# A change to a kernel

A Trainium2 kernel in raw Bass. Each change is traced through the code before it is run; then its result is given, and at the end why.

## The inputs

From the reference program:

~~~python
D_MODEL = 1024
BATCH = 1
SEQ = 512
DEPTH = 1
GRID_W = 64
PLE_DIM = 256
ATT_HEADS = 8
ATT_KV_HEADS = 2
HEAD_DIM = 128
Q_BLOCK = 128
ROPE_THETA = 10000.0
DN_HEADS = 8
DN_DK = 128
DN_DV = 128
CONV_K = 5
CHUNK = 64
EPS = 1e-6
ATT_W = ATT_HEADS * HEAD_DIM
KV_W = ATT_KV_HEADS * HEAD_DIM
DN_KW = DN_HEADS * DN_DK
DN_VW = DN_HEADS * DN_DV
IN_SIZES = (ATT_W, KV_W, KV_W, ATT_W,
            DN_KW, DN_KW, DN_VW, 2 * DN_HEADS, 2 * DN_HEADS, DN_VW,
            D_MODEL, D_MODEL)
IN_W = ATT_W + 2 * KV_W + ATT_W + 2 * DN_KW + DN_VW + 4 * DN_HEADS + DN_VW + 2 * D_MODEL
CTX_LEN = 256
GLA_HEADS = 4
GLA_DK = 64
GLA_DV = 128
GLA_WIDTH = GLA_HEADS * GLA_DV
GATE_RANK = 16
GATE_NORMALIZER = 16.0
POOL_WINDOWS = (2, 4, 8, 16)
POOL_GROUP = 128
POOL_WIDTH = POOL_GROUP * len(POOL_WINDOWS)
MIX_WIDTH = GLA_WIDTH + POOL_WIDTH
Q_COLS = GLA_HEADS * GLA_DK
K_COLS = GLA_HEADS * GLA_DK
V_COLS = GLA_WIDTH
G_COLS = GLA_WIDTH
A_COLS = 2 * GATE_RANK
OFF_K = Q_COLS
def setup_inputs(seed=0):
    out = dict(first_inputs(seed))
    for name, value in second_inputs(seed + 1).items():
        if name != "x":
            out[name + "_2"] = value
    return out
def setup_inputs(seed=0):
    import zlib
    import numpy as np
    out = dict(_drawn_inputs(seed))
    spreads = {}
    factors = {'q_norm': 7.639,
     'k_norm': 8.0,
     'ple_norm': 3.0,
     'norm1_g_2': 3.633,
     'b_decay_2': 3.991,
     'gla_norm_g_2': 23.201,
     'pool_scale_2': 15.747,
     'dn_norm': 5.037,
     'norm_post': 3.817,
     'norm2_g_2': 8.0}
    for name, (base, spread) in spreads.items():
        noise = np.random.default_rng([zlib.crc32(name.encode()), seed]).standard_normal(out[name].shape)
        drawn = base * np.exp(spread * noise) if base else spread * noise
        out[name] = __import__('jax').numpy.asarray(drawn.astype(out[name].dtype))
    for name, factor in factors.items():
        out[name] = (out[name] * factor).astype(out[name].dtype)
    return out
~~~

## The kernel

This version passes the check below. Parts that the changes do not touch are left out, as marked.

~~~python
from contextlib import ExitStack
import numpy as np
import concourse.bass as bass
from concourse import mybir
F32 = mybir.dt.float32
U32 = mybir.dt.uint32
ALU = mybir.AluOpType
ACT = mybir.ActivationFunctionType
AXX = mybir.AxisListType.X
P = 128
SEQ, DM = 512, 1024
NT = SEQ // P
KC = DM // P
EPS = 1e-6
HD = 128
NH, NKV = 8, 2
# ... lines 17 to 21 left out
NTC = CTX // P
CH2 = 64
H2, DK2, DV2 = 4, 64, 128
# ... lines 25 to 30 stand in the diff
WC = 256
NW = 2
LEVELS = 7
C_ID, C_ONE, C_LE, C_GE = 0, 128, 256, 384
C_LV = 512
C_BLE = C_LV + 2 * LEVELS * P
# ... lines 37 to 43 stand in the diff
    i = np.arange(P)
    p, f = i[:, None], i[None, :]
    c = np.zeros((P, C_N), np.float32)
# ... lines 47 to 58 left out
    c[:, C_BGT:C_BGT + P] = same & (p > f)
    c[:, C_BLT:C_BLT + P] = same & (p < f)
    c[:, C_EPS] = EPS
# ... lines 62 to 67 stand in the diff
    ang = np.concatenate([(t // GRID_W).astype(np.float32)[:, None] * inv,
                          (t % GRID_W).astype(np.float32)[:, None] * inv], axis=1)
    rope = np.stack([np.cos(ang), np.sin(ang)], axis=1).astype(np.float32)
# ... lines 71 to 84 left out
class Lane:
    def __init__(self, eng, chain):
        self.eng, self.chain = eng, chain
        self.raised, self.followed = {}, {}
        self.i, self.per, self.at = None, {}, None
    def value(self, table, sem):
        n = table[sem]
        if self.i is None or not self.per.get((id(table), sem), 0):
            return n
        return self.i * self.per[(id(table), sem)] + n
    def did(self, ins, sem=None, also=()):
        sem = self.chain if sem is None else sem
        ins.then_inc(sem, 1)
        self.raised[sem] = self.raised.get(sem, 0) + 1
        self.eng.wait_ge(sem, self.value(self.raised, sem))
        for s in also:
            self.raise_(s)
    def raise_(self, sem, n=1):
        self.raised[sem] = self.raised.get(sem, 0) + n
        self.eng.sem_inc(sem, n)
    def need(self, sem, n=1):
        self.followed[sem] = self.followed.get(sem, 0) + n
        self.eng.wait_ge(sem, self.value(self.followed, sem))
    def enter(self, i, raised, followed):
        self.i = i
        self.per = {}
        for s, n in raised.items():
            self.raised.setdefault(s, 0)
            self.per[(id(self.raised), s)] = n
        for s, n in followed.items():
            self.followed.setdefault(s, 0)
            self.per[(id(self.followed), s)] = n
        self.at = (dict(self.raised), dict(self.followed))
    def leave(self, turns):
        for table, before in ((self.raised, self.at[0]), (self.followed, self.at[1])):
            for s in table:
                per = self.per.get((id(table), s), 0)
                assert table[s] - before.get(s, 0) == per, (s, table[s] - before.get(s, 0), per)
                table[s] = before.get(s, 0) + turns * per
        self.i, self.per = None, {}
def build(nc, a, out, dumps):
    ctx = ExitStack()
    with ctx:
# ... lines 128 to 131 left out
        const = sb("const", C_N)
        ident = const[:, C_ID:C_ID + P]
        ones = const[:, C_ONE:C_ONE + P]
# ... lines 135 to 144 left out
        mod = sb("mod", 48, 2)
# ... lines 146 to 148 left out
        gain = sb("gain", 3 * KC)
        gpar = sb("gpar", 3, 16)
        kcol = sb("kcol", 2, 4)
        ARENA = 44100
        arena = sb("arena", ARENA)
        top = [0]
        def at(off, *shape):
            n = int(np.prod(shape))
            assert off + n <= ARENA, (off, n)
            top[0] = off + n
            v = arena[:, off:off + n]
            if len(shape) == 1:
                return v
            names = "abcde"[:len(shape)]
            return v.rearrange(f"p ({' '.join(names)}) -> p {' '.join(names)}",
                               **{k: s for k, s in zip(names[1:], shape[1:])})
        K = 256
        hT = at(0, KC, SEQ)
        mixT = at(16 * K, KC, SEQ)
        B = 32 * K
# ... lines 169 to 185 left out
        vtok = at(B + 48 * K, NT, NH, HD)
        oacc = at(B + 64 * K, NT, NH, HD)
        state = at(B + 80 * K, 2, NH, HD)
        gbuf = at(top[0], 8, NT, 16)
# ... lines 190 to 207 left out
        xn = at(B + 16 * K, NT, DM)
# ... lines 209 to 236 left out
        kb = at(8 * K, 2, 2, SEQ)
        sprev = at(16 * K, 2, 2, 8, P)
        scm = at(G, 4, SEQ)
# ... lines 240 to 272 stand in the diff
        for k in range(NW):
            s["ld_w", k] = sem(f"ld_w{k}")
        for k in range(2):
            s["ld_win", k] = sem(f"ld_win{k}")
            s["ld_wout", k] = sem(f"ld_wout{k}")
# ... lines 278 to 309 left out
            stream(("wo2", b), a["w_out_2"][0], b * WC, WC)
        def slot_view(n):
            _, _, kc, m = weights[n]
# ... lines 313 to 318 stand in the diff
        def tile_of(d, st):
            return st if d == 0 else NT - 1 - st
        def hcols(d, hg):
            return slice(d * 8 + hg * 4, d * 8 + hg * 4 + 4)
        def spread(v, n=P):
            return v.unsqueeze(2).broadcast_to([P, v.shape[1], n])
        def over(v, m):
            return v.unsqueeze(1).broadcast_to([P, m, v.shape[1]])
        def by4(v):
            return v.rearrange("p (h n) -> p h n", h=4)
# ... lines 329 to 345 left out
        def _(sp):
            issued = [0]
            def load(dst, src, name):
                sp.dma_start(dst, src).then_inc(s[name], 16)
            def stream_to(key):
                while True:
                    n = issued[0]
                    k, src, _, _ = weights[n]
                    if n >= NW:
                        sp.wait_ge(s["w_used"], n - NW + 1)
                    sp.dma_start(slot_view(n), src).then_inc(s["ld_w", n % NW], 16)
# ... lines 357 to 359 left out
            def rows(dst, row, src, n):
                sp.dma_start(dst[row:row + n, :], src.rearrange("(r n) -> r n", n=P)).then_inc(s["ld_vecs"], 16)
# ... lines 362 to 381 left out
            sp.wait_ge(s["phase"], 4 * 3)
# ... lines 383 to 388 left out
            sp.wait_ge(s["phase"], 4 * 4)
# ... lines 390 to 394 left out
            for g in range(2):
                sp.dma_start(pm[:, g, :, :], a["c_pool"][:, g, :, :]).then_inc(s["ld_pm", g], 16)
            stream_to(("p2", 1))
            for g in range(2, 4):
                sp.wait_ge(s["pool_used"], g - 1)
                sp.dma_start(pm[:, g % 2, :, :], a["c_pool"][:, g, :, :]).then_inc(s["ld_pm", g % 2], 16)
            stream_to(("wo2", 3))
            sp.wait_ge(s["phase"], 4 * 6)
# ... lines 403 to 418 stand in the diff
            for name, ap in dumps:
                sp.dma_start(name, ap).then_inc(s["ld_out"], 16)
            sp.wait_ge(s["ld_out"], 16 * (NT + len(dumps)))
        @block.tensor
        def _(pe):
# ... lines 424 to 427 left out
            mm, tr = nc.tensor.matmul, nc.tensor.transpose
            def bank(r):
                n = jobs[r]
                if n >= 4:
                    pe.wait_ge(s["free_" + r], n - 3)
                jobs[r] += 1
                return banks[r][:, n % 4, :]
# ... lines 435 to 440 left out
            def used(n=1):
                for _ in range(n):
                    pe.drain().then_inc(s["w_used"], 1)
# ... lines 444 to 446 left out
            def product(o, pairs):
                for n, (l, r) in enumerate(pairs):
                    m = mm(o, l, r, start=(n == 0), stop=(n == len(pairs) - 1))
                return m
# ... lines 451 to 463 left out
            pe.wait_ge(s["ld_const"], 16)
            pe.wait_ge(s["ld_vecs"], 160)
# ... lines 466 to 488 left out
            for i in range(NH * NT + 1):
                h, t = divmod(i, NT)
                if i < NH * NT:
                    o = bank("s")
                    mm(o, qkT[:, h, t * P:(t + 1) * P], qkT[:, NH + h // (NH // NKV), :], start=True,
                       stop=True).then_inc(s["full_s"], 1)
                if i >= 1:
# ... lines 496 to 499 left out
                    if t == NT - 1:
# ... lines 501 to 503 left out
                        product(o, [(atok[:, k, kv:kv + HD], pT[:, h % 2, k, :]) for k in range(NT)])\
                            .then_inc(s["full_v"], 1)
# ... lines 506 to 524 left out
            m.then_inc(s["full_v"], 1)
            for j in range(24 + 1):
# ... lines 527 to 532 left out
                if j > 16:
                    pe.wait_ge(s["silu_ready"], j)
                    turn("s", [cst[:, (j - 1) % 2, t * P:(t + 1) * P] for t in range(NT)])
            for j in range(16 + 2):
                if j < 16:
                    L.need(s["sq_ready"])
                    o = bank("s")
                    mm(o, ones, cst[:, j % 2, :], start=True, stop=True).then_inc(s["full_s"], 1)
                if j >= 2 + 8:
                    pe.wait_ge(s["norm_ready"], j - 1)
# ... lines 543 to 545 left out
            def ada_slot():
# ... lines 547 to 553 left out
                m.then_inc(s["full_s"], 1)
                used()
                ada[0] += 1
            for n, (st, hg) in enumerate(PAIRS):
# ... lines 558 to 589 left out
                for d in range(2):
                    L.need(s["kbe_ready", d])
                    L.need(s["tt_ready", d])
# ... lines 593 to 599 stand in the diff
                    four("v", lambda h: [(g[C_TT][:, h, :], g[C_VB][:, h, :])] +
                         ([(g[C_Z][:, h, :], state[:, d, hg * 4 + h, :])] if st else []))
                for d in range(2):
# ... lines 603 to 635 left out
            pe.wait_ge(s["ld_p"], 16)
# ... lines 637 to 703 left out
            for g in range(4 + 1):
                if g < 4:
                    pe.wait_ge(s["ld_pm", g % 2], 16 * (g // 2 + 1))
                    o = bank("v")
                    product(o, [(p2[:, k, g * P:(g + 1) * P], pm[:, g % 2, k, :]) for k in range(NT)])\
                        .then_inc(s["full_v"], 1)
                    pe.drain().then_inc(s["pool_used"], 1)
                if g >= 1:
                    L.need(s["mT_ready"])
                    o = bank("s")
                    mm(o, wpool[:, g - 1, :], pmT[:, (g - 1) % 2, :], start=True, stop=True)\
                        .then_inc(s["full_s"], 1)
            phase(5)
            L.need(s["a2_ready"], 4)
            for t in range(NT + NTC):
# ... lines 719 to 724 left out
                m.then_inc(s["full_s"], 1)
            L.need(s["la_ready"], NT + NTC)
            for d in range(2):
                for m2 in range(2):
# ... lines 729 to 732 left out
                    m.then_inc(s["full_s"], 1)
# ... lines 734 to 736 left out
                    m.then_inc(s["full_s"], 1)
            for t in range(NT + NTC):
# ... lines 739 to 742 left out
                m.then_inc(s["full_s"], 1)
            L.need(s["kst_ready"], NT + NTC)
            L.need(s["k2_ready"])
            for n in range(12):
                for d in range(2):
# ... lines 748 to 753 left out
                    m.then_inc(s["full_v"], 1)
            L.need(s["qb_ready"], 4)
            L.need(s["sprev_ready"])
            for h in range(H2):
                m2, hp = h // 2, slice((h % 2) * 64, (h % 2) * 64 + 64)
                for d in range(2):
# ... lines 760 to 763 left out
                    m.then_inc(s["full_v"], 1)
# ... lines 765 to 775 left out
                m.then_inc(s["full_s"], 1)
                L.need(s["sq2_ready"])
                o = bank("s")
                mm(o, ones, eb[:, h % 2, :], start=True, stop=True).then_inc(s["full_s"], 1)
            L.need(s["cat_ready"], 8)
            for c0 in (0, 4):
# ... lines 782 to 785 left out
                m.then_inc(s["full_v"], 1)
# ... lines 787 to 797 left out
            pe.wait_ge(s["ld_wrt"], 32)
            for t in range(NT):
                token_tile("v", wrt, t, h3T, 0, 36)
            for c0 in (0, 4):
                o = bank("v")
                for c in range(4):
# ... lines 804 to 812 stand in the diff
                    nv[0] += 1
                    pe.wait_ge(s["free_v"], i * VJ + (v0 + k - 3))
                    return psv[:, (v0 + k) % 4, :]
                def sbank():
                    k = ns[0]
# ... lines 818 to 837 stand in the diff
            L = Lane(act, s["chain_s"])
            seen = [0]
            A = nc.scalar.activation
            def full():
                L.need(s["full_s"])
                seen[0] += 1
                return pss[:, (seen[0] - 1) % 4, :]
# ... lines 845 to 853 left out
            def phase(n):
                act.sem_inc(s["phase"])
# ... lines 856 to 871 left out
            for i in range(NH * NT):
                L.need(s["negmax_ready"])
                b = full()
                if i >= 2:
                    act.wait_ge(s["pT_ready"], i - 1)
# ... lines 877 to 879 left out
            def gate(tmp, func):
                n = ntmp[0]
                ntmp[0] += 1
                if n >= 2:
                    act.wait_ge(s["tmp_used"], n - 1)
# ... lines 885 to 890 left out
            act.wait_ge(s["ld_gpar"], 32)
# ... lines 892 to 905 left out
            for j in range(16 + 3):
# ... lines 907 to 909 left out
                if 1 <= j <= 16:
                    n = j - 1
                    if n >= 2:
                        act.wait_ge(s["norm_ready"], n - 1)
# ... lines 914 to 925 left out
            for n, (st, hg) in enumerate(PAIRS):
                for d in range(2):
                    g = grp[d]
# ... lines 929 to 935 stand in the diff
                for d in range(2):
                    g = grp[d]
                    L.need(s["x_ready", d])
# ... lines 939 to 980 left out
            for t in range(NT + NTC):
                b = full()
                if t >= 2:
                    act.wait_ge(s["la_ready"], t - 1)
# ... lines 985 to 988 left out
            for n in range(4):
                d, m2 = divmod(n, 2)
                b = full()
                if n >= 2:
                    act.wait_ge(s["qb_ready"], n - 1)
# ... lines 994 to 1003 left out
            for h in range(H2):
                b = full()
                if h >= 2:
                    act.wait_ge(s["o2_ready"], h - 1)
# ... lines 1008 to 1013 left out
            for t in range(NT):
                L.need(s["lg_ready"])
                L.did(A(rtr[:, 7, 0:4], lg[:, 0:4], ACT.Exp, bias=rtr[:, 8, 0:1], accum_out=rtr[:, 8, 1:2]),
                      s["lexp_ready"])
# ... lines 1018 to 1030 stand in the diff
            L = Lane(pool, s["chain_p"])
            TT = nc.gpsimd.tensor_tensor
            def phase(n):
                pool.sem_inc(s["phase"])
# ... lines 1035 to 1038 left out
            for n, (st, hg) in enumerate(PAIRS):
                H4 = slice(hg * 4, hg * 4 + 4)
                for d in range(2):
# ... lines 1042 to 1049 stand in the diff
                    g = grp[d]
                    L.need(s["l_ready", d])
                    for k in range(2):
                        lv = const[:, C_LV + (d * LEVELS + k) * P:C_LV + (d * LEVELS + k + 1) * P]
                        L.did(TT(g[C_C0 + k], g[C_D1], over(lv, 4), ALU.mult), s["c_ready", d])
                for k in range(2, LEVELS):
                    for d in range(2):
# ... lines 1057 to 1061 left out
                        lv = const[:, C_LV + (d * LEVELS + k) * P:C_LV + (d * LEVELS + k + 1) * P]
                        L.did(TT(g[C_C0 + k % 2], g[C_D1], over(lv, 4), ALU.mult), s["c_ready", d])
                        if k == 2:
# ... lines 1065 to 1071 stand in the diff
                            L.need(s["e_ready", d])
                            L.need(s["glast_ready", d])
                            L.did(TT(g[C_E], g[C_E], qT[:, H4, t * P:(t + 1) * P], ALU.mult), s["qg_ready", d])
                for d in range(2):
                    L.need(s["zz_ready", d], 2)
            phase(3)
# ... lines 1078 to 1083 stand in the diff
            seen = [0]
            V = nc.vector
            def full():
                L.need(s["full_v"])
                seen[0] += 1
                return psv[:, (seen[0] - 1) % 4, :]
            def phase(n):
                dve.sem_inc(s["phase"])
# ... lines 1092 to 1095 left out
                L.did(V.tensor_scalar(v, v, 1.0 / n, EPS, ALU.mult, ALU.add), s["rs_in"])
                L.need(s["rs_out"])
                L.did(V.reciprocal(v, v))
            def mul(o, x, y, *sig):
                L.did(V.tensor_tensor(o, x, y, ALU.mult), *sig)
            def add(o, x, y, *sig):
                L.did(V.tensor_tensor(o, x, y, ALU.add), *sig)
# ... lines 1103 to 1113 left out
            for t in range(NT):
                if t == 0:
                    dve.wait_ge(s["ld_x"], 64)
# ... lines 1117 to 1125 left out
                L.did(V.tensor_copy(gb[:, t, :], b[:, 0:32]), s["free_v"])
            dve.wait_ge(s["ld_rope"], 16)
            dve.wait_ge(s["ld_qkn"], 32)
            for t in range(NT):
                dve.wait_ge(s["atok_ready"], 17 + t)
# ... lines 1131 to 1147 left out
            for i in range(NH * NT + 1):
                if i < NH * NT:
                    dve.wait_ge(s["full_s"], S_ATT + i + 1)
# ... lines 1151 to 1153 left out
                if i >= 1:
# ... lines 1155 to 1161 left out
                    if h >= 2 and t == 0:
                        dve.wait_ge(s["oT_ready"], h - 1)
                    L.did(V.tensor_copy(pT[:, h % 2, :, t * P:(t + 1) * P], by4(b)), s["pT_ready"], [s["free_v"]])
                    if t == NT - 1:
                        b = full()
                        L.did(V.tensor_copy(oT[:, h, :], b), s["oT_ready"], [s["free_v"]])
# ... lines 1168 to 1179 left out
            dve.wait_ge(s["ld_gpar"], 32)
# ... lines 1181 to 1188 left out
            L.did(V.tensor_copy(gz[1], b[:, 0:64].rearrange("p (t n) -> p t n", t=NT)), s["gG_ready"],
                  [s["free_v"]])
            L.need(s["ga_ready"])
            mul(gz[4], gz[3], gz[2])
            for j in range(24):
                b = full()
                if j >= 2:
                    dve.wait_ge(s["silu_ready"], j - 1)
# ... lines 1197 to 1205 left out
            for j in range(16):
# ... lines 1207 to 1209 left out
                v = qT[:, j, :] if j < 8 else kT[:, j - 8, :]
                mul(v, v, r, s["norm_ready"])
            phase(2)
# ... lines 1213 to 1219 stand in the diff
                    L.did(V.tensor_scalar(g[C_D1], x, 0.0, None, ALU.max))
                    L.did(V.tensor_scalar(x, x, 0.0, None, ALU.min), s["x_ready", d])
                for d in range(2):
                    g, t = grp[d], tile_of(d, st)
                    L.need(s["d1_ready", d])
                    b = full()
                    mul(g[C_D1], by4(b), g[C_D1], s["free_v"])
# ... lines 1227 to 1233 stand in the diff
                    g = grp[d]
                    L.need(s["c_ready", d])
                    b = full()
                    L.did(V.tensor_tensor(g[C_T], over(ident, 4), g[C_C0], ALU.subtract))
                    L.did(V.tensor_tensor(g[C_TT], over(ident, 4), by4(b), ALU.subtract), s["tt_ready", d],
                          [s["free_v"], s["t_ready", d]])
# ... lines 1240 to 1246 left out
                        L.did(V.tensor_tensor(g[C_TT], g[C_TT], by4(b), ALU.subtract), s["tt_ready", d],
                              [s["free_v"]] * (2 if k < LEVELS - 1 else 1))
                for d in range(2):
                    b = full()
                    L.did(V.tensor_copy(grp[d][C_VN], by4(b)), s["vn_ready", d], [s["free_v"]])
# ... lines 1252 to 1256 left out
                        L.did(V.tensor_copy(o, by4(b)), s["free_v"])
# ... lines 1258 to 1302 left out
            dve.wait_ge(s["ld_rows"], 32)
            dve.wait_ge(s["ld_res"], 64)
# ... lines 1305 to 1308 left out
                    L.did(V.tensor_copy(x1T[:, c0:c0 + 4, t * P:(t + 1) * P], by4(b)), s["x1T_ready"],
                          [s["free_v"]])
# ... lines 1311 to 1340 left out
                    L.did(V.tensor_copy(v2[:, t, b2 * 256:(b2 + 1) * 256], b[:, 0:256]), s["free_v"])
# ... lines 1342 to 1344 left out
                    L.did(V.tensor_copy(a2T[0:RANK, d, c0:c0 + n], b[0:RANK, 0:n]), s["a2_ready"], [s["free_v"]])
# ... lines 1346 to 1348 left out
                    L.did(V.tensor_copy(p2[:, t, b2 * 256:(b2 + 1) * 256], b[:, 0:256]), s["p2_ready"],
                          [s["free_v"]])
            for g in range(4):
                b = full()
                if g >= 2:
                    dve.wait_ge(s["cat_ready"], g - 1)
                L.did(V.tensor_copy(pmT[:, g % 2, :], b), s["mT_ready"], [s["free_v"]])
# ... lines 1356 to 1359 left out
                L.did(V.scalar_tensor_tensor(y, z, -1.0, z, ALU.mult, ALU.max), s["absz_ready"])
# ... lines 1361 to 1401 left out
                L.did(V.tensor_copy(gtrow[:, c0:c0 + 512], b), s["free_v"])
# ... lines 1403 to 1417 left out
            iota = const[:, C_IOTA:C_IOTA + NE]
            R = [rtr[:, k, :] for k in range(10)]
            L.did(V.memset(R[0][:, 0:8], -1e30))
            for t in range(NT):
                b = full()
                L.did(V.tensor_copy(lg, b[:, 0:36]), s["free_v"])
# ... lines 1424 to 1438 left out
                L.did(V.tensor_tensor(R[8][:, 2:3], R[1][:, 9:10], R[1][:, 8:9], ALU.subtract), s["lg_ready"])
                L.need(s["lexp_ready"])
                L.did(V.tensor_scalar(R[8][:, 3:4], R[8][:, 2:3], 1.0, None, ALU.add))
# ... lines 1442 to 1476 stand in the diff
                squares(x3[:, t, :], ss[:, t:t + 1], jr)
            inv_root(ss[:, 0:NT], DM)
            dve.wait_ge(s["ld_rowf"], 16)
# ... lines 1480 to 1496 left out
~~~

## The check

Each version is built for the chip and then run in the instruction-level simulator with its race detector on. The run must end, and the outputs must be finite and agree with the reference within bounds. A version can fail by a data race, a semaphore race, a deadlock, NaN or inf, wrong values, a read of memory that it has not written, or a refusal by the build. The simulator fills memory that was never written with NaN and refuses most reads of bytes that still belong to an earlier tile.

## Change 1, to the kernel above

~~~diff
--- before.py
+++ after.py
@@ -25,6 +25,10 @@
 RANK = 16
 WINDOWS = (2, 4, 8, 16)
 NE, NG, EPG, DE = 32, 4, 8, 256
+CAP = 64
+ROUNDS = SEQ // CAP
+SLOTS = ROUNDS * NE * CAP
+XPT = 4
 O_AQ, O_AK, O_AV, O_AZ = 0, 1024, 1280, 1536
 O_DQ, O_DB, O_DZ, O_GA, O_GD = 2560, 5632, 5664, 6688, 7712
 O2_Q, O2_K, O2_V, O2_G, O2_A, O2_P = 0, 256, 512, 1024, 1536, 1568
@@ -37,7 +41,9 @@
 C_BGE, C_BGT, C_BLT = C_BLE + P, C_BLE + 2 * P, C_BLE + 3 * P
 C_EPS = C_BLE + 4 * P
 C_IOTA = C_EPS + 4
-C_N = C_IOTA + 32
+C_TOK = C_IOTA + 32
+C_LT = C_TOK + NT
+C_N = C_LT + P
 V_PRE, V_DN, V_N1, V_N2, V_GLA, V_PS, V_BADA, V_C, V_CC = 0, 8, 9, 17, 25, 26, 30, 78, 86
 V_N = 94
 def shape_constants():
@@ -62,6 +68,8 @@
     c[:, C_EPS + 1] = HD * EPS
     c[:, C_EPS + 2] = 1.0
     c[:, C_IOTA:C_IOTA + 32] = np.arange(32)
+    c[:, C_TOK:C_TOK + NT] = p + P * np.arange(NT)
+    c[:, C_LT:C_LT + P] = p < f
     nf = HD // 4
     inv = (np.float32(ROPE_THETA) ** (-np.arange(nf, dtype=np.float32) / np.float32(nf))).astype(np.float32)
     t = np.arange(SEQ)
@@ -240,33 +248,59 @@
         x3 = x1
         yacc = xn
         h3T = h2T
-        hid = at(16 * K, 2, 2, SEQ)
-        sil = at(24 * K, 4, SEQ)
         rowf = at(B, DM)
         rowg = at(B + 4 * K, DM)
         wrt = at(B + 8 * K, KC, 36)
-        gcol = at(B + 12 * K, 2, NT)
+        xg = at(16 * K, 2, DM)
+        xe = at(24 * K, 2, KC, CAP)
+        sil = at(28 * K, 2, 2 * CAP)
+        hid = at(29 * K, 2, 2 * CAP)
+        yb = at(0, 2, DM)
         win = at(B + 48 * K, 2, KC, 2 * DE)
         wout = at(top[0], 2, 2, DM)
-        gates = at(top[0], NT, NE)
         rtr = at(top[0], 10, NE)
         lg = at(top[0], 36)
         jr = at(top[0], DM)
+        pick = at(top[0], NT, 2, NE)
+        picked = at(top[0], NT, NE)
+        place = at(top[0], NT, NE)
+        ewt = at(top[0], NT, 2)
+        eid = at(top[0], NT, 2)
+        slot_f = at(top[0], NT, 2)
+        slot_u = at(top[0], 2 * NT).bitcast(U32)
+        tmax = at(top[0], 16)
+        turns_u = at(top[0], 2).bitcast(U32)
+        table = at(top[0], 2, CAP)
+        index = at(top[0], ROUNDS * NE + 4).bitcast(U32)
+        icol = at(top[0], 2).bitcast(U32)
+        zero = at(top[0], P)
+        ygat = at(top[0], 2, NT, DM)
+        back_f = at(top[0], ROUNDS, 2 * NT)
+        back_u = at(top[0], ROUNDS, 2 * NT).bitcast(U32)
+        bcol = at(top[0], 2 * NT).bitcast(U32)
+        tround = at(top[0], NT, 2)
+        def scratch(name, *shape):
+            return nc.dram_tensor(name, list(shape), F32, kind="Internal").ap()
+        xn_dram = scratch("xn_dram", SEQ, DM)
+        table_dram = scratch("table_dram", SLOTS, 1)
+        y_dram = scratch("y_dram", NE * CAP + 1, DM)
+        y_store = y_dram[0:NE * CAP, :].rearrange("(i q c) n -> i q c n", q=XPT, c=CAP)
         psv = ctx.enter_context(nc.psum_tensor("psv", [P, 4, 512], F32))
         pss = ctx.enter_context(nc.psum_tensor("pss", [P, 4, 512], F32))
-        names = """chain_v chain_s chain_p phase full_v free_v full_s free_s w_used
-            ld_const ld_vecs ld_x ld_rope ld_qkn ld_gpar ld_res ld_p ld_rows ld_ctx ld_small ld_rowf ld_wrt
-            cols_ready xn_ready hT_ready rs_in rs_out atok_ready rope_ready qkT_ready negmax_ready
-            probs_ready probsn_ready pT_ready oT_ready tmp_ready tmp_used oz_ready
-            ga_ready ga_step gg_ready gG_ready conv_ready silu_ready vtok_ready sq_ready rt_ready norm_ready ktok_ready
-            on_ready onT_ready dz_ready mixT_ready mo_ready x1_ready x1T_ready pinT_ready sg_ready x2_ready
-            mod_ready h2_ready hc_ready p2_ready mT_ready k2_ready a2_ready z_ready absz_ready lz_ready la_ready
-            bexp_ready qb_ready kexp_ready kst_ready sprev_ready sc_ready o2_ready sq2_ready rt2_ready cat_ready
-            x3_ready h3_ready lg_ready lexp_ready ld_out moe_used sil_ready sil_free hid_ready y_ready out_ready
-            pool_used""".split()
+        names = """chain_v chain_s chain_p phase full_v free_v full_s free_s w_used ld_const ld_vecs ld_x ld_rope
+            ld_qkn ld_gpar ld_res ld_p ld_rows ld_ctx ld_small ld_rowf ld_wrt cols_ready xn_ready hT_ready
+            rs_in rs_out atok_ready rope_ready qkT_ready negmax_ready probs_ready probsn_ready pT_ready
+            oT_ready tmp_ready tmp_used oz_ready ga_ready ga_step gg_ready gG_ready conv_ready silu_ready
+            vtok_ready sq_ready rt_ready norm_ready ktok_ready on_ready dz_ready mixT_ready mo_ready
+            x1_ready x1T_ready pinT_ready sg_ready x2_ready mod_ready h2_ready hc_ready p2_ready mT_ready
+            k2_ready a2_ready z_ready absz_ready lz_ready la_ready bexp_ready qb_ready kexp_ready kst_ready
+            sprev_ready sc_ready o2_ready sq2_ready rt2_ready cat_ready x3_ready h3_ready lg_ready
+            lexp_ready ld_out moe_used sil_ready hid_ready out_ready picked_ready icol_ready bcol_ready combined yacc_ready xn_saved table_zeroed
+            slots_ready scattered table_loaded index_ready xg_k0 xg_k1 xe_ready y1_ready st_y0 st_y1
+            ygat_ready turns_ready sil_used pool_used""".split()
         s = {n: sem(n) for n in names}
-        for n in ("r_copied e_ready glast_ready x_ready d1_ready d2_ready l_ready kcol_ready at_pre at_ready "
-                  "c_ready t_ready tt_ready zz_ready vb_ready kbe_ready kdec_ready qg_ready nwt_ready vn_ready "
+        for n in ("e_ready glast_ready x_ready d1_ready d2_ready l_ready at_pre at_ready "
+                  "c_ready t_ready tt_ready zz_ready kbe_ready kdec_ready qg_ready nwt_ready vn_ready "
                   "group_done").split():
             for d in range(2):
                 s[n, d] = sem(f"{n}{d}")
@@ -313,6 +347,10 @@
             return wslot[:, n % NW, 0:kc * m].rearrange("p (c n) -> p c n", c=kc)
         win_src = a["w_expert_in_2"][0].rearrange("(i k) (c p) n -> i k p c n", k=2, p=P)
         wout_src = a["w_expert_out_2"][0].rearrange("(i k) (c p) n -> i k p c n", k=2, p=P)
+        win_next, wout_next = win_src[1:NE // 2], wout_src[1:NE // 2]
+        def rounds_of(eng):
+            eng.wait_ge(s["turns_ready"], 1)
+            return eng.value_load(turns_u[0:1, 0:1], min_val=1, max_val=ROUNDS)
         S_ATT = 2 + 24 + 12
         PAIRS = [(st, hg) for st in range(NT) for hg in range(2)]
         C_X, C_D1, C_E, C_C0, C_C1, C_T, C_TT, C_Z, C_VB, C_KBE, C_KDEC, C_VN = range(12)
@@ -403,16 +441,29 @@
             load(wrt[:, :, 0:4], a["w_router_group_2"][0].rearrange("(c p) n -> p c n", p=P), "ld_wrt")
             load(wrt[:, :, 4:36], a["w_router_expert_2"][0].rearrange("(c p) n -> p c n", p=P), "ld_wrt")
             load(rowf, a["final_norm_g_2"].rearrange("(a n) -> a n", a=1).partition_broadcast(P), "ld_rowf")
+            for t in range(NT):
+                sp.wait_ge(s["x3_ready"], t + 1)
+                load(xn_dram[t * P:(t + 1) * P, :], xn[:, t, :], "xn_saved")
+            sp.wait_ge(s["slots_ready"], 1)
+            load(table_dram.rearrange("(p n) o -> p (n o)", p=P), zero, "table_zeroed")
+            load(y_dram[NE * CAP:, :].rearrange("o (p n) -> (o p) n", p=KC), zero[0:KC, :], "table_zeroed")
             for k in range(2):
                 sp.dma_start(win[:, k, :, :], win_src[0, k]).then_inc(s["ld_win", k], 16)
                 sp.dma_start(wout[:, k, :, :], wout_src[0, k]).then_inc(s["ld_wout", k], 16)
-            win_next = win_src[1:NE // 2]
-            wout_next = wout_src[1:NE // 2]
-            with sp.Fori(0, NE // 2 - 1) as i:
-                for k in range(2):
-                    sp.wait_ge(s["moe_used"], i * 2 + (k + 1))
-                    sp.dma_start(win[:, k, :, :], win_next[i, k]).then_inc(s["ld_win", k], 16)
-                    sp.dma_start(wout[:, k, :, :], wout_next[i, k]).then_inc(s["ld_wout", k], 16)
+            sp.wait_ge(s["scattered"], 16 * 2 * NT)
+            load(table, table_dram.rearrange("(b p n) o -> p b (n o)", b=2, p=P), "table_loaded")
+            rounds = rounds_of(sp)
+            with sp.Fori(0, rounds) as r:
+                with sp.Fori(0, NE // 2 - 1) as i:
+                    for k in range(2):
+                        sp.wait_ge(s["moe_used"], r * NE + i * 2 + (k + 1))
+                        sp.dma_start(win[:, k, :, :], win_next[i, k]).then_inc(s["ld_win", k], 16)
+                        sp.dma_start(wout[:, k, :, :], wout_next[i, k]).then_inc(s["ld_wout", k], 16)
+                with sp.If(r + 1 < rounds):
+                    for k in range(2):
+                        sp.wait_ge(s["moe_used"], r * NE + (NE - 1 + k))
+                        sp.dma_start(win[:, k, :, :], win_src[0, k]).then_inc(s["ld_win", k], 16)
+                        sp.dma_start(wout[:, k, :, :], wout_src[0, k]).then_inc(s["ld_wout", k], 16)
             for t in range(NT):
                 sp.wait_ge(s["out_ready"], t + 1)
                 sp.dma_start(out[0, t * P:(t + 1) * P, :], x3[:, t, :]).then_inc(s["ld_out"], 16)
@@ -593,7 +644,6 @@
                     four("s", lambda h: [(grp[d][C_KBE][:, h, :], grp[d][C_TT][:, h, :])])
                 for d in range(2):
                     g = grp[d]
-                    L.need(s["vb_ready", d])
                     L.need(s["nwt_ready", d])
                     if st:
                         pe.wait_ge(s["group_done", d], n - 1)
@@ -804,9 +854,27 @@
                     m = mm(o[:, c * P:(c + 1) * P], mod[:, 40 + c0 + c, 0:1].broadcast_to([P, P]), ident,
                            start=True, stop=True)
                 m.then_inc(s["full_v"], 1)
+            L.need(s["picked_ready"], NT)
+            for t in range(NT):
+                o = bank("v")
+                product(o[:, 0:NE], [(ones, picked[:, q, :]) for q in range(t)] +
+                        [(const[:, C_LT:C_LT + P], picked[:, t, :])]).then_inc(s["full_v"], 1)
+            o = bank("v")
+            product(o[:, 0:NE], [(ones, picked[:, q, :]) for q in range(NT)]).then_inc(s["full_v"], 1)
+            pe.wait_ge(s["table_loaded"], 16)
+            turn_slots = bank("v")
+            for k in range(2):
+                m = tr(turn_slots[0:CAP, k * P:(k + 1) * P], table[:, k, :], ident)
+            m.then_inc(s["full_v"], 1)
+            pe.wait_ge(s["xg_k0"], 16)
+            o = bank("v")
+            for c in range(KC):
+                m = tr(o[:, c * CAP:(c + 1) * CAP], xg[0:CAP, 0, c * P:(c + 1) * P], ident[0:CAP, 0:CAP])
+            m.then_inc(s["full_v"], 1)
             v0, s0 = jobs["v"], jobs["s"]
-            VJ, SJ = 20, 4
-            with pe.Fori(0, NE // 2) as i:
+            VJ, SJ = 3 * XPT, 2 * XPT
+            rounds = rounds_of(pe)
+            with pe.Fori(0, rounds * (NE // XPT)) as i:
                 nv, ns = [0], [0]
                 def vbank():
                     k = nv[0]
@@ -818,20 +886,29 @@
                     ns[0] += 1
                     pe.wait_ge(s["free_s"], i * SJ + (s0 + k - 3))
                     return pss[:, (s0 + k) % 4, :]
-                for k in range(2):
-                    pe.wait_ge(s["ld_win", k], i * 16 + 16)
-                    for j in range(2):
-                        for get, full, c0 in ((sbank, "full_s", 0), (vbank, "full_v", DE)):
-                            o = get()
-                            product(o, [(win[:, k, c, c0 + j * P:c0 + (j + 1) * P], h3T[:, c, :])
-                                        for c in range(KC)]).then_inc(s[full], 1)
-                    pe.wait_ge(s["hid_ready"], i * 4 + (2 * k + 2))
-                    pe.wait_ge(s["ld_wout", k], i * 16 + 16)
-                    for t in range(NT):
-                        for c0 in (0, 512):
-                            o = vbank()
-                            product(o, [(hid[:, k, c, t * P:(t + 1) * P], wout[:, k, c, c0:c0 + 512])
-                                        for c in range(2)]).then_inc(s["full_v"], 1)
+                for q in range(XPT):
+                    k = q % 2
+                    nth = i * (XPT // 2) + (q // 2 + 1)
+                    pe.wait_ge(s["ld_win", k], nth * 16)
+                    pe.wait_ge(s["xe_ready"], i * XPT + (q + 1))
+                    for get, full, c0 in ((sbank, "full_s", 0), (vbank, "full_v", DE)):
+                        o = get()
+                        for j in range(2):
+                            m = product(o[:, j * CAP:(j + 1) * CAP],
+                                        [(win[:, k, c, c0 + j * P:c0 + (j + 1) * P], xe[:, k, c, :])
+                                         for c in range(KC)])
+                        m.then_inc(s[full], 1)
+                    pe.wait_ge(s[f"xg_k{1 - k}"], nth * 16 if k == 0 else nth * 16 + 16)
+                    o = vbank()
+                    for c in range(KC):
+                        m = tr(o[:, c * CAP:(c + 1) * CAP], xg[0:CAP, 1 - k, c * P:(c + 1) * P],
+                               ident[0:CAP, 0:CAP])
+                    m.then_inc(s["full_v"], 1)
+                    pe.wait_ge(s["hid_ready"], i * XPT + (q + 1))
+                    pe.wait_ge(s["ld_wout", k], nth * 16)
+                    for get, full, c0 in ((sbank, "full_s", 0), (vbank, "full_v", 512)):
+                        product(get()[0:CAP, :], [(hid[:, k, c * CAP:(c + 1) * CAP], wout[:, k, c, c0:c0 + 512])
+                                                  for c in range(2)]).then_inc(s[full], 1)
                     pe.drain().then_inc(s["moe_used"], 1)
         @block.scalar
         def _(act):
@@ -929,7 +1006,7 @@
                     if n:
                         L.need(s["group_done", d])
                     b = full()
-                    L.did(A(g[C_X], by4(b), ACT.Copy), s["r_copied", d])
+                    L.did(A(g[C_X], by4(b), ACT.Copy))
                     L.did(A(g[C_E], by4(b), ACT.Exp), s["e_ready", d], [s["free_s"]])
                     last = P - 1 if d == 0 else 0
                     L.did(A(glast[:, d, :], g[C_E][:, :, last], ACT.Copy), s["glast_ready", d])
@@ -1018,13 +1095,29 @@
                 L.need(s["lg_ready"])
                 L.did(A(rtr[:, 8, 2:3], rtr[:, 8, 2:3], ACT.Exp), s["lexp_ready"])
             q0 = seen[0]
-            with act.Fori(0, NE // 2) as i:
-                L.enter(i, {s["sil_ready"]: 4, s["free_s"]: 4}, {s["full_s"]: 4, s["sil_free"]: 4})
-                for n in range(4):
-                    L.need(s["full_s"])
-                    L.need(s["sil_free"])
-                    L.did(A(sil[:, n, :], pss[:, (q0 + n) % 4, :], ACT.Silu), s["sil_ready"], [s["free_s"]])
-                L.leave(NE // 2)
+            act.sem_inc(s["st_y0"], 16)
+            act.sem_inc(s["st_y1"], 16)
+            act.sem_inc(s["ygat_ready"], 16)
+            rounds = rounds_of(act)
+            with act.Fori(0, rounds) as r:
+                act.wait_ge(s["ygat_ready"], r * (32 * NT) + 16)
+                with act.Fori(0, NE // XPT) as ir:
+                    i = r * (NE // XPT) + ir
+                    L.enter(i, {s["sil_ready"]: XPT, s["free_s"]: 2 * XPT, s["chain_s"]: XPT},
+                            {s["full_s"]: 2 * XPT, s["sil_used"]: XPT, s["y1_ready"]: XPT})
+                    for q in range(XPT):
+                        k = q % 2
+                        L.need(s["full_s"])
+                        L.need(s["sil_used"])
+                        L.did(A(sil[:, k, :], pss[:, (q0 + 2 * q) % 4, 0:2 * CAP], ACT.Silu), s["sil_ready"],
+                              [s["free_s"]])
+                        L.need(s["full_s"])
+                        act.wait_ge(s[f"st_y{k}"], (i * (XPT // 2) + (q // 2 + 1)) * 16)
+                        L.did(A(yb[0:CAP, k, 0:512], pss[0:CAP, (q0 + 2 * q + 1) % 4, :], ACT.Copy), None,
+                              [s["free_s"]])
+                        L.need(s["y1_ready"])
+                        act.dma_start(y_store[ir, q], yb[0:CAP, k, :]).then_inc(s[f"st_y{k}"], 16)
+                    L.leave(0)
             root(ss[:, 0:NT])
         @block.gpsimd
         def _(pool):
@@ -1042,8 +1135,7 @@
                     g, t = grp[d], tile_of(d, st)
                     if n:
                         L.need(s["group_done", d])
-                    L.did(TT(g[C_VB], vtok[:, t, H4, :], spread(gbuf[:, 3, t, hcols(d, hg)]), ALU.mult),
-                          s["vb_ready", d])
+                    L.did(TT(g[C_VB], vtok[:, t, H4, :], spread(gbuf[:, 3, t, hcols(d, hg)]), ALU.mult))
                     L.did(TT(g[C_KBE], ktok[:, t, H4, :], spread(gbuf[:, 4, t, hcols(d, hg)]), ALU.mult),
                           s["kbe_ready", d])
                 for d in range(2):
@@ -1065,7 +1157,6 @@
                             L.need(s["at_pre", d])
                             L.did(TT(g[C_X], g[C_X], over(tri[d], 4), ALU.mult), s["at_ready", d])
                         if k == 3:
-                            L.need(s["kcol_ready", d])
                             L.did(TT(g[C_KDEC], ktok[:, t, H4, :], spread(kcol[:, d, :]), ALU.mult),
                                   s["kdec_ready", d])
                         if k == 4:
@@ -1078,6 +1169,46 @@
             phase(4)
             phase(5)
             phase(6)
+            pool.wait_ge(s["xn_saved"], 16 * NT)
+            pool.wait_ge(s["table_zeroed"], 16)
+            for t in range(NT):
+                for k in range(2):
+                    nc.gpsimd.indirect_dma_start(
+                        table_dram, bass.IndirectOffsetOnAxis(slot_u[:, 2 * t + k:2 * t + k + 1], 0),
+                        const[:, C_TOK + t:C_TOK + t + 1], None).then_inc(s["scattered"], 16)
+            def gather(k):
+                nc.gpsimd.indirect_dma_start(
+                    xg[0:CAP, k, :], None, xn_dram, bass.IndirectOffsetOnAxis(icol[0:CAP, k:k + 1], 0))\
+                    .then_inc(s[f"xg_k{k}"], 16)
+            L.need(s["index_ready"])
+            for k in range(2):
+                L.did(nc.gpsimd.tensor_copy(icol[0:CAP, k:k + 1], index[0:CAP, k:k + 1]))
+                gather(k)
+            rounds = rounds_of(pool)
+            with pool.Fori(0, rounds) as r:
+                with pool.Fori(0, NE // XPT) as ir:
+                    i = r * (NE // XPT) + ir
+                    for q in range(XPT):
+                        k = q % 2
+                        pool.wait_ge(s["xe_ready"], i * XPT + (q + 1))
+                        nc.gpsimd.tensor_copy(icol[0:CAP, k:k + 1], index[0:CAP, bass.ds(i * XPT + (q + 2), 1)])\
+                            .then_inc(s["icol_ready"], 1)
+                        pool.wait_ge(s["icol_ready"], i * XPT + (q + 1))
+                        gather(k)
+                for k in range(2):
+                    pool.wait_ge(s[f"st_y{k}"], r * (NE // 2 * 16) + (NE // 2 * 16 + 16))
+                pool.wait_ge(s["combined"], r + 1)
+                nc.gpsimd.tensor_copy(bcol, back_u[:, bass.ds(r, 1), :].rearrange("p o n -> p (o n)"))\
+                    .then_inc(s["bcol_ready"], 1)
+                pool.wait_ge(s["bcol_ready"], r + 1)
+                for t in range(NT):
+                    for k in range(2):
+                        nc.gpsimd.indirect_dma_start(
+                            ygat[:, k, t, :], None, y_dram,
+                            bass.IndirectOffsetOnAxis(bcol[:, 2 * t + k:2 * t + k + 1], 0))\
+                            .then_inc(s["ygat_ready"], 16)
+            for k in range(2):
+                pool.wait_ge(s[f"xg_k{k}"], rounds * (NE // 2 * 16) + 16)
         @block.vector
         def _(dve):
             L = Lane(dve, s["chain_v"])
@@ -1213,7 +1344,6 @@
             for n, (st, hg) in enumerate(PAIRS):
                 for d in range(2):
                     g, t = grp[d], tile_of(d, st)
-                    L.need(s["r_copied", d])
                     L.need(s["e_ready", d])
                     x = g[C_X]
                     L.did(V.tensor_tensor(x, x, spread(gbuf[:, 1, t, hcols(d, hg)]), ALU.subtract))
@@ -1227,7 +1357,7 @@
                     mul(g[C_D1], g[C_D1], spread(gbuf[:, 3, t, hcols(d, hg)]), s["l_ready", d])
                     L.need(s["d2_ready", d])
                     last = P - 1 if d == 0 else 0
-                    L.did(V.tensor_copy(kcol[:, d, :], g[C_X][:, :, last]), s["kcol_ready", d])
+                    L.did(V.tensor_copy(kcol[:, d, :], g[C_X][:, :, last]))
                     b = full()
                     mul(g[C_X], by4(b), g[C_X], s["at_pre", d], [s["free_v"]])
                 for d in range(2):
@@ -1442,35 +1572,84 @@
                 mul(R[8][:, 3:4], R[8][:, 3:4], R[8][:, 1:2])
                 L.did(V.reciprocal(R[8][:, 4:5], R[8][:, 3:4]))
                 mul(R[8][:, 5:6], R[8][:, 4:5], R[8][:, 2:3])
-                L.did(V.tensor_scalar(R[6], iota, R[3][:, 8:9], R[8][:, 4:5], ALU.is_equal, ALU.mult))
-                L.did(V.tensor_scalar(R[5], iota, R[3][:, 9:10], R[8][:, 5:6], ALU.is_equal, ALU.mult))
-                add(gates[:, t, :], R[5], R[6])
+                for k in range(2):
+                    L.did(V.tensor_copy(ewt[:, t, k:k + 1], R[8][:, 4 + k:5 + k]))
+                    L.did(V.tensor_copy(eid[:, t, k:k + 1], R[3][:, 8 + k:9 + k]))
+                    L.did(V.tensor_scalar(pick[:, t, k, :], iota, R[3][:, 8 + k:9 + k], None, ALU.is_equal))
+                add(picked[:, t, :], pick[:, t, 0, :], pick[:, t, 1, :])
+                L.raise_(s["picked_ready"])
             for c0 in (0, 512):
                 b = full()
                 L.did(V.tensor_copy(rowg[:, c0:c0 + 512], b), s["free_v"])
-            L.did(V.memset(yacc[:, :, :], 0.0))
-            L.raise_(s["sil_free"], 4)
+            for t in range(NT):
+                b = full()
+                L.did(V.tensor_copy(place[:, t, :], b[:, 0:NE]), s["free_v"])
+                for k in range(2):
+                    u = tmax[:, 0:1]
+                    mul(R[5], pick[:, t, k, :], place[:, t, :])
+                    L.did(V.tensor_reduce(u, R[5], AXX, ALU.add))
+                    L.did(V.tensor_scalar(R[6][:, 0:ROUNDS - 1], iota[:, 1:ROUNDS], float(CAP), u, ALU.mult, ALU.is_le))
+                    L.did(V.tensor_reduce(tmax[:, 1:2], R[6][:, 0:ROUNDS - 1], AXX, ALU.add))
+                    L.did(V.tensor_copy(tround[:, t, k:k + 1], tmax[:, 1:2]))
+                    L.did(V.scalar_tensor_tensor(u, tmax[:, 1:2], float((NE - 1) * CAP), u, ALU.mult, ALU.add))
+                    L.did(V.scalar_tensor_tensor(slot_f[:, t, k:k + 1], eid[:, t, k:k + 1], float(CAP), u,
+                                                 ALU.mult, ALU.add))
+            b = full()
+            L.did(V.tensor_reduce(tmax[:, 2:3], b[:, 0:NE], AXX, ALU.max), s["free_v"])
+            L.did(V.tensor_scalar(tmax[:, 8:8 + ROUNDS], iota[:, 0:ROUNDS], float(CAP), tmax[:, 2:3], ALU.mult, ALU.is_lt))
+            L.did(V.tensor_reduce(tmax[:, 3:4], tmax[:, 8:8 + ROUNDS], AXX, ALU.add))
+            L.did(V.tensor_copy(turns_u[:, 0:1], tmax[:, 3:4]), s["turns_ready"])
+            L.did(V.memset(zero, 0.0))
+            rnd, slf = tround.rearrange("p t k -> p (t k)"), slot_f.rearrange("p t k -> p (t k)")
+            for r in range(ROUNDS):
+                o = back_f[:, r, :]
+                L.did(V.tensor_scalar(o, slf, float(-NE * CAP * (r + 1)), None, ALU.add))
+                L.did(V.scalar_tensor_tensor(o, rnd, float(r), o, ALU.is_equal, ALU.mult))
+                L.did(V.tensor_scalar(o, o, float(NE * CAP), None, ALU.add))
+            L.did(V.tensor_copy(back_u, back_f))
+            L.did(V.memset(yacc, 0.0))
+            L.did(V.memset(index[:, ROUNDS * NE:], 0))
+            L.did(V.tensor_copy(slot_u, slot_f.rearrange("p t k -> p (t k)")), s["slots_ready"])
+            b = full()
+            L.did(V.tensor_copy(index[0:CAP, 0:ROUNDS * NE], b[0:CAP, 0:ROUNDS * NE]), s["index_ready"],
+                  [s["free_v"]])
+            def to_xe(b, k):
+                o = xe[:, k, :, :]
+                L.did(V.tensor_tensor(o, b.rearrange("p (c n) -> p c n", c=KC), spread(gain[:, 16:24], CAP),
+                                      ALU.mult), s["free_v"])
+                add(o, o, spread(mod[:, 24:32, 0], CAP), s["xe_ready"])
+            to_xe(full(), 0)
+            L.raise_(s["sil_used"], 2)
             q0 = seen[0]
-            with dve.Fori(0, NE // 2) as i:
-                L.enter(i, {s["chain_v"]: 2, s["hid_ready"]: 4, s["y_ready"]: 16, s["free_v"]: 20, s["sil_free"]: 4},
-                        {s["full_v"]: 20, s["sil_ready"]: 4})
-                nv = 0
-                for k in range(2):
-                    L.did(V.tensor_copy(gcol[:, k, :], gates[:, :, bass.ds(i * 2 + k, 1)].rearrange("p t o -> p (t o)")))
-                    for j in range(2):
+            rounds = rounds_of(dve)
+            dve.sem_inc(s["combined"])
+            with dve.Fori(0, rounds) as r:
+                with dve.Fori(0, NE // XPT) as ir:
+                    i = r * (NE // XPT) + ir
+                    L.enter(i, {s["hid_ready"]: XPT, s["free_v"]: 3 * XPT, s["sil_used"]: XPT, s["xe_ready"]: XPT,
+                                s["y1_ready"]: XPT},
+                            {s["full_v"]: 3 * XPT, s["sil_ready"]: XPT})
+                    for q in range(XPT):
+                        k = q % 2
                         L.need(s["sil_ready"])
                         L.need(s["full_v"])
-                        L.did(V.tensor_tensor(hid[:, k, j, :], psv[:, (q0 + nv) % 4, :], sil[:, 2 * k + j, :],
-                                              ALU.mult), s["hid_ready"], [s["free_v"], s["sil_free"]])
-                        nv += 1
-                    for t in range(NT):
-                        for c0 in (0, 512):
-                            L.need(s["full_v"])
-                            v = yacc[:, t, c0:c0 + 512]
-                            L.did(V.scalar_tensor_tensor(v, psv[:, (q0 + nv) % 4, :], gcol[:, k, t:t + 1], v,
-                                                         ALU.mult, ALU.add), s["y_ready"], [s["free_v"]])
-                            nv += 1
-                L.leave(NE // 2)
+                        L.did(V.tensor_tensor(hid[:, k, :], psv[:, (q0 + 3 * q) % 4, 0:2 * CAP], sil[:, k, :], ALU.mult),
+                              s["hid_ready"], [s["free_v"], s["sil_used"]])
+                        L.need(s["full_v"])
+                        to_xe(psv[:, (q0 + 3 * q + 1) % 4, :], 1 - k)
+                        L.need(s["full_v"])
+                        dve.wait_ge(s[f"st_y{k}"], (i * (XPT // 2) + (q // 2 + 1)) * 16)
+                        L.did(V.tensor_copy(yb[0:CAP, k, 512:DM], psv[0:CAP, (q0 + 3 * q + 2) % 4, :]), s["y1_ready"],
+                              [s["free_v"]])
+                    L.leave(0)
+                dve.wait_ge(s["ygat_ready"], r * (32 * NT) + (32 * NT + 16))
+                for t in range(NT):
+                    for k in range(2):
+                        ins = V.scalar_tensor_tensor(yacc[:, t, :], ygat[:, k, t, :], ewt[:, t, k:k + 1],
+                                                     yacc[:, t, :], ALU.mult, ALU.add)
+                        ins.then_inc(s["yacc_ready"], 1)
+                        dve.wait_ge(s["yacc_ready"], r * (2 * NT) + (2 * t + k + 1))
+                dve.sem_inc(s["combined"])
             for t in range(NT):
                 mul(yacc[:, t, :], yacc[:, t, :], rowg)
                 add(x3[:, t, :], x3[:, t, :], yacc[:, t, :])
~~~

### Trace

1. Diff in order.
- Constants: `CAP`=64, `ROUNDS`=8, `SLOTS`=16384, `XPT`=4; new columns `C_TOK`, `C_LT`.
- Arena: `xg`, `xe`, `sil`, `hid`, `yb`, routing tiles, `ygat`; DRAM `xn_dram`, `table_dram`, `y_dram`; `yacc = xn` stays.
- Semaphores: many new; `r_copied`, `vb_ready`, `kcol_ready` and `onT_ready` go.
- `rounds_of` on five engines.
- SP: four saves of `xn`, two zeroing stores, a table load, weight streaming per round.
- PE: `vb_ready` wait gone; prefix sums, table transpose, four experts per trip.
- ACT: `r_copied` gone; Silu, half of `yb`, stores.
- Pool: `vb_ready` and `kcol_ready` gone; scatters, gathers, combine gathers.
- DVE: slot arithmetic, `memset(yacc)`, `to_xe`, expert loop, weighted combine.

2. Space. `win` starts at 80*256 = 20480 and takes 8192, `wout` 4096: 32768. `rtr`, `lg`, `jr` bring 34148. The tiles from `pick` to `zero` take 256+128+128+8*4+16+2+128+260+2+128 = 1080: 35228. `ygat` takes 8192: 43420. `back_f`, `back_u`, `bcol`, `tround` take 272: 43692, under 44100 words. Low area: `xg` 4096..6144, `xe` to 7168, `sil` to 7424, `hid` to 7680, below B = 8192.

3. Are the removed waits still covered? Pool writes C_VB through `L.did`, which waits for completion, then raises `kbe_ready`; PE needs `kbe_ready` before its first product of the group. ACT's copy to C_X completes before `e_ready`, which DVE needs. DVE's `kcol` copy completes before the product raising `at_pre`, and Pool needs `at_pre` at k == 2, before reading `kcol` at k == 3. All three have a printed replacement.

4. Slot arithmetic. A place of 70 for expert 3 gives round 1 (64 <= 70, 128 > 70). Slot = 70 + 1984 + 192 = 2246 = 2048 + 192 + 6, as wanted. `back` for r=1 gives 2246 - 4096 + 2048 = 198, row 3*64+6 of `y_dram`; for other rounds 2048, the zero row, inside NE*CAP+1 rows. The table loads as block b, partition p, 64 entries; transposed, column b*128+p = round*32+expert. That agrees with `index` at `i*XPT + q + 2`, whose highest column is 255+2 = 257, inside 260, the last four being memset.

5. Expert loop, PSUM. Per q, PE makes s: gate, y low; v: up, transpose, y high. ACT reads `q0+2q` and `q0+2q+1`; DVE reads `q0+3q`, +1, +2. The jobs per trip, 8 and 12, are multiples of 4, so banks repeat. `free_v` is raised 3 per q, 12 per trip, agreeing with `VJ`; `free_s` 8 agrees with `SJ`. The Lane assertion balances, `chain_s` included (one `None` signal per q).

6. Gather hand-off. The first trip at q=0 needs `xg_k1` >= 16, from the initial gather. Pool at q=0 waits `xe_ready` >= 1, so DVE has consumed slot 0's transpose, then gathers expert 2 into slot 0; PE at q=1 needs `xg_k0` >= 32. A middle trip i=3, q=2 needs `xg_k1` >= 8*16, seven loop gathers plus the first. The last wait is rounds*256+16. `icol` is rewritten only after the previous gather of that slot has been consumed, so its descriptors no longer need the column.

7. Stores and combine. `st_y{k}` begins at 16 by `act.sem_inc`, and every user waits for one more 16 before rewriting `yb`. Pool waits 272 at r=0: 16 stores plus the seed. `ygat_ready` goes 16, 272, 528; DVE waits 272 before combining, and ACT waits 272 before round 1 overwrites `y_dram`. `combined` 1 lets round 0 gather, 2 lets round 1. No cycle is found. Weights: SP's `moe_used` of r*32+i*2+k+1, and 31+k at the round's end, follow PE's 32 per round.

8. `xn` and `yacc`. SP waits `x3_ready` t+1 and then issues `load(xn_dram[...], xn[:, t, :], "xn_saved")`, 16 per tile, 64 in all. Since `yacc = xn`, DVE's `L.did(V.memset(yacc, 0.0))` writes all the bytes that these DMAs read. What orders the memset after them? The only wait on `xn_saved` is Pool's `pool.wait_ge(s["xn_saved"], 16 * NT)`. The name is new, so no left-out unchanged line can hold another.

9. An indirect order for step 8? Before the memset, DVE waits on `full_v` for the router, row, prefix and count products. PE's waits there are `ld_wrt` and DVE's own signals `h3_ready`, `picked_ready` and `free_v`. SP issues the `wrt` loads ahead of the saves, so their completion tells nothing of later reads. `table_loaded` is waited on by PE only for the job after the count job; DVE takes that job after the memset. `slots_ready` is raised after the memset too, so everything SP does behind it comes too late. The Trainium skill's DMA page gives the completion semaphore as the only order an author has. The DMA reads and the memset are therefore unordered: a write after read race on SBUF, also able to save zeros as tokens.

10. `table_zeroed`. SP issues two DMAs on it, the table and the zero row, for 32 in total, while Pool has `pool.wait_ge(s["table_zeroed"], 16)`. Can both contribute? The same page warns that two DMAs in flight on one semaphore can fill a wait with each other's engine increments. Nothing separates these two, so 16 can mean a mixture, and scatters can meet an unfinished zero store. This is a second, separate fault, a semaphore race with a DRAM race behind it.

11. Other places. `scattered` is waited at 128, the full eight scatters; `turns_ready` follows the completed `turns_u` write; `zero` is memset before `slots_ready`. These hold.

12. Ranking. Both faults are present on every schedule as missing order. The memset of `yacc` comes before `slots_ready`, and SP issues the zeroing stores only after that signal, so the race on `xn`/`yacc` is met first. The shared wait on `table_zeroed` is the runner-up. The forecast is a data race between SP's saves of `xn` and DVE's memset.

Verdict before the run: it fails with a data race (chance of passing: 4 in 100).

### Result

The version failed with a data race.

~~~text
RaceCondition: Single-core race (core 0)
WRITE(arena) without proper synchronization with prior op READ(arena) that updates xn_saved to 16, but this WRITE only waited on xn_saved >= 0. The prior op is SDMA packets on HWDGE queue of SP (qSPDynamicHW) engines 0,1,2,3,4,5,6,7,8,9,10,11,12,13,14,15 (#128 on engine 0).
Prior Instruction I-273 :  SP DMACopy wait:S[x3_ready]>=1 out=[dt.float32@xn_dram_set:[[1024, 128], [1, 1024]]] in=[dt.float32@arena_set+12288:[[44100, 128], [1, 1024]]] queue=qSPDynamicHW mode=Copy oob_is_err=True cce_op=AluOpType.bypass single_packet=False ant_dge_precooked=True  update:S[xn_saved]+=16
Current Instruction I-13628 : DVE Memset wait:S[chain_v]>=781 out=[dt.float32@arena_set+12288:[[44100, 128], [1, 4096]]] mode=Const constant=0  update:S[chain_v]++1
~~~

## Trying a fix

Step 8 of the trace found this fault: I-273 is SP's first save of `xn`, I-13628 is `memset(yacc)`, both at arena+12288, with `xn_saved` >= 0 known to DVE. DVE needs all four saves, 64. The separate short count of step 10, `table_zeroed` at 16 of 32, is mended too.

~~~diff
--- before.py
+++ after.py
@@ -1171,5 +1171,5 @@
             phase(6)
             pool.wait_ge(s["xn_saved"], 16 * NT)
-            pool.wait_ge(s["table_zeroed"], 16)
+            pool.wait_ge(s["table_zeroed"], 32)
             for t in range(NT):
                 for k in range(2):
@@ -1608,4 +1608,5 @@
                 L.did(V.tensor_scalar(o, o, float(NE * CAP), None, ALU.add))
             L.did(V.tensor_copy(back_u, back_f))
+            dve.wait_ge(s["xn_saved"], 16 * NT)
             L.did(V.memset(yacc, 0.0))
             L.did(V.memset(index[:, ROUNDS * NE:], 0))
~~~

At 64 all four saves have finished reading, so the memset follows them. They need only `x3_ready`, raised earlier by DVE, so no cycle arises. At 32 both zeroing stores have landed before any scatter or `ygat` gather, and Pool gets `slots_ready` through SP. No space is added. The loops' counts balance on paper; what remains is a fault in the dynamic rounds or in left-out lines that the first stop hid. A pass is likely. Chance of passing: 80 in 100.

The patched version stopped with an error in the simulator.

~~~text
RuntimeError: Attempt to update semaphore #205 ygat_ready in software dma but it must start at 0 and instead its value is 16
~~~

### A second try, on top of the first

The race that the first try named is gone: the run now passes the memset, and a fault that it hid shows. The message says that `ygat_ready` holds 16 when a software DMA first updates it, and must start at 0. The 16 is ACT's seed, `act.sem_inc(s["ygat_ready"], 16)`; the DMA is Pool's first `ygat` gather in round 0. `st_y0` and `st_y1` are likewise seeded with 16 before ACT's stores; the Trainium skill's DMA page asks for 0 at a semaphore's first DMA use. A repair drops the three seeds and takes 16 off each wait that counted them. ACT's guard on `y_dram` can use `combined` >= r + 1 instead: 1 is DVE's start, and each later step follows DVE's wait for that round's gathers.

~~~diff
--- before.py
+++ after.py
@@ -1096,10 +1096,7 @@
                 L.did(A(rtr[:, 8, 2:3], rtr[:, 8, 2:3], ACT.Exp), s["lexp_ready"])
             q0 = seen[0]
-            act.sem_inc(s["st_y0"], 16)
-            act.sem_inc(s["st_y1"], 16)
-            act.sem_inc(s["ygat_ready"], 16)
             rounds = rounds_of(act)
             with act.Fori(0, rounds) as r:
-                act.wait_ge(s["ygat_ready"], r * (32 * NT) + 16)
+                act.wait_ge(s["combined"], r + 1)
                 with act.Fori(0, NE // XPT) as ir:
                     i = r * (NE // XPT) + ir
@@ -1113,5 +1110,5 @@
                               [s["free_s"]])
                         L.need(s["full_s"])
-                        act.wait_ge(s[f"st_y{k}"], (i * (XPT // 2) + (q // 2 + 1)) * 16)
+                        act.wait_ge(s[f"st_y{k}"], (i * (XPT // 2) + q // 2) * 16)
                         L.did(A(yb[0:CAP, k, 0:512], pss[0:CAP, (q0 + 2 * q + 1) % 4, :], ACT.Copy), None,
                               [s["free_s"]])
@@ -1197,5 +1194,5 @@
                         gather(k)
                 for k in range(2):
-                    pool.wait_ge(s[f"st_y{k}"], r * (NE // 2 * 16) + (NE // 2 * 16 + 16))
+                    pool.wait_ge(s[f"st_y{k}"], r * (NE // 2 * 16) + NE // 2 * 16)
                 pool.wait_ge(s["combined"], r + 1)
                 nc.gpsimd.tensor_copy(bcol, back_u[:, bass.ds(r, 1), :].rearrange("p o n -> p (o n)"))\
@@ -1640,9 +1637,9 @@
                         to_xe(psv[:, (q0 + 3 * q + 1) % 4, :], 1 - k)
                         L.need(s["full_v"])
-                        dve.wait_ge(s[f"st_y{k}"], (i * (XPT // 2) + (q // 2 + 1)) * 16)
+                        dve.wait_ge(s[f"st_y{k}"], (i * (XPT // 2) + q // 2) * 16)
                         L.did(V.tensor_copy(yb[0:CAP, k, 512:DM], psv[0:CAP, (q0 + 3 * q + 2) % 4, :]), s["y1_ready"],
                               [s["free_v"]])
                     L.leave(0)
-                dve.wait_ge(s["ygat_ready"], r * (32 * NT) + (32 * NT + 16))
+                dve.wait_ge(s["ygat_ready"], r * (32 * NT) + 32 * NT)
                 for t in range(NT):
                     for k in range(2):
~~~

All three semaphores start at 0, and only DMAs raise them. Pool then waits for 256 on each `st_y` per round, and DVE for 256 on `ygat_ready`, which is 16 stores and 8 + 8 gathers' half-pairs at 16 each. ACT's `combined` wait closes no cycle, since DVE raises the first count before its rounds. New risks are the first `st_y` waits, which ask for 0 through a register, and later rounds or the final lines, not yet reached. A pass is likely. Chance of passing: 80 in 100.

The patched version passed the check.

The patched version passed in the simulator; it was not run on a chip. It cures both faults that stopped runs. The hunks for `table_zeroed` and the `st_y` seeds were not tested alone. ACT now waits for DVE's combining, not only the gathers; `ygat_ready` >= r * (32 * NT) would be enough. In the first forecast, "They need only `x3_ready`" leaves out SP's earlier wait on `phase`, and the lines where DVE raises `x3_ready` are left out; that they come before the memset is borne out by the runs that went past it, not by printed code. In the second forecast, "DVE for 256 on `ygat_ready`" is false: eight gathers per round add 128.

## Why change 1 failed

The rule that decides the first fault is that a DMA's full completion count is its ordering; it comes from the Trainium skill's page on DMA. Before the change, no DMA read `xn` here, so the memset of `yacc` needed no such wait. A chip could be harmed too: a late save would store zeros as token rows in `xn_dram`. How often that would happen was not measured.

The second fault has its own rule, from the same page: a semaphore must be 0 at its first DMA use, which the simulator's message here asks of a software DMA. The simulator refused the seeded `ygat_ready` at a software DMA. It had not refused the same seeding on `st_y0` and `st_y1`, whose stores ACT issues and Pool waits for ahead of that gather.

The trace in hindsight. The forecast was right about the first stop, and by the real cause: steps 8 and 9 decided it.

Step 7 missed the fault that the first one hid. It follows the 16 put on `ygat_ready` by `act.sem_inc` through the counts, and does not ask whether a semaphore that DMAs raise may start there.

Two steps miscount. Step 2: "`back_f`, `back_u`, `bcol`, `tround` take 272"; they take 64 + 64 + 8 + 8 = 144, so the total is 43564, still under 44100. Step 7: "`ygat_ready` goes 16, 272, 528; DVE waits 272 before combining, and ACT waits 272 before round 1"; 32*NT is 128, so in the failing version it goes 16, 144, 272, and both waits are 144.

Two more statements are loose. Step 1 lists the semaphores that go but omits `sil_free` and `y_ready`. Step 3 says PE needs `kbe_ready` "before its first product of the group"; PE's wait stands beside the one on `tt_ready`, which DVE raises from an earlier PE product of the same group. It still precedes the product that reads `C_VB`, so the step's conclusion holds.

Step 10's fault on `table_zeroed` is real in the code, with two DMAs giving 32 against a wait for 16.

To carry over. When a change adds a DMA that reads a buffer with an alias, such as `xn` and `yacc`, list every later write under either name and check that its engine, directly or through a chain of waits, follows that DMA's full completion count. For each semaphore that a software DMA (one that Pool issues) raises, check also that it stands at 0 when the first such DMA uses it.
